# Hymba layer: sliding-window attention and gated linear attention with output projection

A Trainium2 kernel in Tile, and a series of changes to it. Each change is traced through the code, then its result is given.

The kernel walks the sequence in super-blocks of 1024 tokens, each with a gated-linear-attention phase, an attention phase and an output phase. Weight slabs are taken in the order of the list `order`, loaded by `w_load`, and split by `w_split` into a high and a low float32r part, so that `gemm` accumulates three products per contraction slab in PSUM. The generators `unit`, `tail` and the `side` functions are advanced by `tick` between matmuls, and evacuations are deferred through `defer`. Activations live in 61 slots of tag `u`, larger scratch tiles in four slots of tag `t`, and the linear-attention score tiles `CN0` and `CN1` in PSUM tiles of one bank each. Tile supplies the semaphores and gives each tile its slot at its first write.

## The inputs

The reference program's inputs, by name, type and shape:

~~~text
x: float32 [1, 2048, 1024]
p: float32 [1, 1, 2048, 256]
ln_in_g: float32 [1024]
ln_in_b: float32 [1024]
w_in: float32 [1, 1024, 3600]
w_gla_gate: float32 [1, 16, 256]
b_gla_gate: float32 [1, 256]
rel_bias: float32 [1, 8, 257]
gla_norm_g: float32 [1, 4, 128]
w_out: float32 [1, 1024, 1024]
w_ple: float32 [1, 256, 1024]
w_ple_gate: float32 [1, 1024, 1024]
b_ple_gate: float32 [1, 1024]
ln_g: float32 [1, 1024]
ln_b: float32 [1, 1024]
~~~

## The kernel

This version passes the check below. Parts that the changes do not touch are left out, as marked.

~~~python
import heapq
from contextlib import ExitStack
import numpy as np
import concourse.bacc as bacc
import concourse.bass as bass
import concourse.tile as tile
from concourse import mybir
from concourse._compat import with_exitstack
from concourse.bass_utils import run_bass_kernel_spmd
import concourse._compat as _compat
def _quiet(msg, *args, **kwargs):
    kwargs.pop("level", None)
_compat.warn_once_per_call_stack = _quiet
_compat.log.warn_once_per_call_stack = _quiet
try:
    bass.log.warn_once_per_call_stack = _quiet
except Exception:
    pass
F32 = mybir.dt.float32
F32R = mybir.dt.float32r
I32 = mybir.dt.int32
AF = mybir.ActivationFunctionType
OP = mybir.AluOpType
AX = mybir.AxisListType
NEG = -1e30
ALPHA = 2.0 ** 0.25
NU = 61
DELAY = 1
LN_EPS = 1e-5
RMS_EPS = 1e-6
TAU_INV = 1.0 / 16.0
QSCALE = 0.125
@with_exitstack
def hymba_layer_kernel(
    ctx: ExitStack,
    tc: tile.TileContext,
    x: bass.AP,
    p: bass.AP,
    wi: bass.AP,
    wv: bass.AP,
    wo: bass.AP,
# ... lines 42 to 48 left out
):
    nc = tc.nc
    seq = x.shape[0]
    NSB = seq // 1024
    base = ctx.enter_context(tc.tile_pool(name="base", bufs=1))
    pool_w = ctx.enter_context(tc.tile_pool(name="pool_w", bufs=8))
    pool_r = ctx.enter_context(tc.tile_pool(name="pool_r", bufs=2))
    pool_u = ctx.enter_context(tc.tile_pool(name="pool_u", bufs=NU))
    pool_p = ctx.enter_context(tc.tile_pool(name="pool_p", bufs=5))
    pool_t = ctx.enter_context(tc.tile_pool(name="pool_t", bufs=4))
    small = ctx.enter_context(tc.tile_pool(name="small", bufs=4))
    dram = ctx.enter_context(tc.tile_pool(name="dram", bufs=1, space=bass.MemoryType.DRAM))
    pproj = ctx.enter_context(tc.tile_pool(name="pproj", bufs=2, space=bass.MemoryType.PSUM))
    ptp = ctx.enter_context(tc.tile_pool(name="ptp", bufs=1, space=bass.MemoryType.PSUM))
    def U(name, dt=F32):
        return pool_u.tile([128, 512], dt, name=name, tag="u")
# ... lines 65 to 68 left out
    def defer(n, fn, heap=pend):
        clock["n"] += 1
        heapq.heappush(heap, (clock["t"] + n, clock["n"], fn))
    def run_pend(limit, heap=pend):
        while heap and heap[0][0] <= limit:
            heapq.heappop(heap)[2]()
    def step(sd):
        try:
            w = next(sd["gen"])
            sd["due"] += (1 if w is None else w) * sd["scale"]
            sd["done"] += 1
            if sd["done"] == sd["limit"]:
                sd["over"] = True
        except StopIteration:
            sd["over"] = True
    def tick():
        clock["t"] += 1
        run_pend(clock["t"])
        run_pend(clock["t"], lazy)
        for sd in list(sides):
            while not sd["over"] and sd["due"] <= clock["t"]:
                step(sd)
    def set_side(gen, scale=1.0, delay=0.0, limit=None, carry=False):
        sides.append({"gen": gen, "scale": scale, "due": clock["t"] + 1 + delay, "done": 0,
                      "limit": limit, "over": False, "carry": carry})
    def end_sides(every=False):
        for sd in list(sides):
            while not sd["over"] and (every or not sd["carry"]):
                step(sd)
        sides[:] = [sd for sd in sides if not sd["over"]]
    def end_pend():
        run_pend(1 << 60)
# ... lines 101 to 103 left out
    ident = base.tile([128, 128], F32, name="ident")
    anti = base.tile([128, 128], F32, name="anti")
    jp = U("jp", I32)[:, 0:128]
    nc.gpsimd.iota(jp, pattern=[[1, 128]], base=0, channel_multiplier=-1)
    nc.gpsimd.tensor_scalar(ident, jp, 0.0, None, op0=OP.is_equal)
    nc.vector.tensor_scalar(anti, jp, 0.0, None, op0=OP.is_lt)
    nc.vector.memset(anti[64:128, 0:64], 0.0)
    vecs = base.tile([128, 30], F32, name="vecs")
# ... lines 112 to 114 left out
    hbpg = base.tile([128, 8], F32, name="hbpg")
    nc.vector.tensor_scalar(hbpg, vecs[:, 16:24], 0.5, None, op0=OP.mult)
    nhalf = base.tile([128, 8], F32, name="nhalf")
    nc.vector.memset(nhalf, -0.5)
    state = [[base.tile([128, 128], F32, name=f"st{s}_{i}") for i in range(2)] for s in range(2)]
    for s in range(2):
        nc.vector.memset(state[s][0], 0.0)
    wgt = base.tile([128, 256], F32R, name="wgt")
    def copy_split(src, hi, lo, lo_eng):
        nc.vector.tensor_copy(hi, src)
        lo_eng.tensor_tensor(lo, src, hi.bitcast(F32), op=OP.subtract)
    def rstd_of(var, eps, n):
        v1 = small.tile([128, 4], F32, name="v1")
        nc.vector.tensor_scalar(v1[:, :n], var, eps, None, op0=OP.add)
        r = small.tile([128, 4], F32, name="rstd")
        nc.gpsimd.tensor_tensor(r[:, :n], v1[:, :n], nhalf[:, :n], op=OP.pow)
        return r
    def x_load(sb, g, blocks=range(4)):
        xs = []
        for b in blocks:
            t0 = sb * 1024 + g * 512 + b * 128
            xs.append([U("x"), U("x")])
            for hf in range(2):
                nc.sync.dma_start(xs[-1][hf], x[t0:t0 + 128, hf * 512:(hf + 1) * 512])
        return xs
    def pair_stat(sts):
        mv = small.tile([128, 2, 2], F32, name="bmv2")
        for b, st in enumerate(sts):
            nc.vector.bn_aggr(mv[:, b, :], st)
        return mv, rstd_of(mv[:, :, 1], LN_EPS, 2)
    def pair_nm(mv, r):
        nm = small.tile([128, 2], F32, name="nmr2")
        nc.vector.scalar_tensor_tensor(nm, mv[:, :, 0], -1.0, r[:, 0:2], op0=OP.mult, op1=OP.mult)
        return nm
    def x_stat(xs, blocks):
        sts = []
        for b in blocks:
            st = small.tile([128, 2, 6], F32, name="bst")
            for i, h in enumerate(xs[b]):
                nc.vector.bn_stats(st[:, i, :], h)
            sts.append(st)
            yield
        mr = pair_stat(sts)
        yield
        nm = pair_nm(*mr)
        yield mr[1], nm
    def x_half(t, r, nm, b, eng):
        if eng is nc.scalar:
            nc.scalar.activation(t, t, AF.Identity, bias=nm[:, b:b + 1], scale=r[:, b:b + 1])
        else:
            eng.tensor_scalar(t, t, r[:, b:b + 1], nm[:, b:b + 1], op0=OP.mult, op1=OP.add)
    def x_norm(xs, on_act=False):
        for b in range(4):
            st = small.tile([128, 2, 6], F32, name="bst")
            for i, h in enumerate(xs[b]):
                nc.vector.bn_stats(st[:, i, :], h)
            mv = small.tile([128, 2], F32, name="bmv")
            nc.vector.bn_aggr(mv, st)
            r = rstd_of(mv[:, 1:2], LN_EPS, 1)
            yield
            if on_act:
                nm = small.tile([128, 1], F32, name="nmr")
                nc.vector.scalar_tensor_tensor(nm, mv[:, 0:1], -1.0, r[:, 0:1], op0=OP.mult, op1=OP.mult)
            for t in xs[b]:
                if on_act:
                    nc.scalar.activation(t, t, AF.Identity, bias=nm, scale=r[:, 0:1])
                else:
                    nc.vector.tensor_scalar(t, t, mv[:, 0:1], r[:, 0:1], op0=OP.subtract, op1=OP.mult)
            yield
    def ln_T(g, xs, pst, blocks=range(4)):
        c0 = blocks[0] * 128
        c = slice(c0, c0 + 128 * len(blocks))
        for k in range(8):
            ps = pst()
            for b in blocks:
                nc.tensor.transpose(ps[:, b * 128:(b + 1) * 128],
                                    xs[b][k // 4][:, (k % 4) * 128:(k % 4 + 1) * 128], ident)
            t = U("t")
            nc.scalar.activation(t[:, c], ps[:, c], AF.Identity, bias=lnb[:, k:k + 1], scale=lng[:, k:k + 1])
            if c0 == 0:
                hT_hi[k][g] = U("hh", F32R)
                hT_lo[k][g] = U("hl", F32R)
            copy_split(t[:, c], hT_hi[k][g][:, c], hT_lo[k][g][:, c],
                       nc.vector if k % 2 or len(blocks) < 4 else nc.gpsimd)
            yield
    order = []
    wt = {}
    def w_tile(pool, dt, i, name, tag="w"):
        n = order[i].shape[1] * order[i].shape[2]
        return pool.tile([128, 1088], dt, name=name, tag=tag)[:, 0:n].rearrange(
            "p (k c) -> p k c", c=order[i].shape[2])
    def w_load(i, pool=pool_r, tag="r"):
        if i >= len(order) or i in wt:
            return
        wt[i] = w_tile(pool, F32, i, "wraw", tag)
        nc.sync.dma_start(wt[i], order[i])
    def w_split(i, part=None):
        if i not in wt or isinstance(wt[i], tuple) and len(wt[i]) == 2:
            return
        if part != "lo":
            raw = wt[i]
            hi = w_tile(pool_w, F32R, i, "whi")
            if part == "act":
                nc.scalar.activation(hi, raw, AF.Copy)
            else:
                nc.vector.tensor_copy(hi, raw)
            wt[i] = (raw, hi, None)
        if part in (None, "lo"):
            raw, hi, _ = wt[i]
            lo = w_tile(pool_w, F32R, i, "wlo")
            nc.gpsimd.tensor_tensor(lo, raw, hi.bitcast(F32), op=OP.subtract)
            wt[i] = (hi, lo)
    def w_next(i):
        w_split(i)
        w_load(i + 2)
    def w_done(i):
        del wt[i]
        defer(DELAY, lambda: w_next(i + 4), lazy)
    def gemm(i, ks, c0, rhs, evac, last, cols=slice(0, 512), ps=None, lo_last=False):
        w_split(i)
        hi, lo = wt[i]
        if ps is None:
            ps = pproj.tile([128, 512], F32, name="proj")
        n = 3 * ks
        j = 0
        job = [[(k, hi, 0), (k, hi, 1), (k, lo, 0)] for k in range(ks)]
        if lo_last:
            job = [j[:2] for j in job] + [j[2:] for j in job]
        for k, l, m in sum(job, []):
            nc.tensor.matmul(ps[:, cols], lhsT=l[:, c0 + k, :], rhs=rhs(k)[m][:, cols],
                             start=(j == 0), stop=(j == n - 1))
            j += 1
# ... lines 247 to 250 left out
        if evac:
            defer(1, lambda: evac(ps))
    def h_rhs(g):
        return lambda k: (hT_hi[k][g], hT_lo[k][g])
    AQ, AK, AV, AG, GQ, GK, GV, GG = 0, 4, 8, 12, 16, 18, 20, 24
    for sb in range(NSB):
        order += [wv[0], wv[1], wi[GQ], wi[GK]]
        order += [wi[GV + 2], wi[GV + 3], wi[GQ + 1], wi[GK + 1]]
        order += [wi[GG], wi[GG + 1]]
        for h in range(4):
            order += [wi[AK + h], wi[AV + h], wi[AQ + h], wi[AG + h]]
        order += [wi[GG + 2], wi[GG + 3]]
        order += [wo[s] for s in range(8)]
        for g in range(2):
            order += [wple[0], wple[1]] + [wpg[s] for s in range(8)]
    cur = [0]
    def take(n):
        c = cur[0]
        cur[0] += n
        return list(range(c, c + n))
    def load_rows():
        rows = []
        for i in range(2):
            for hf in range(2):
                t = pool_p.tile([128, 640], F32, name="rows", tag="p")
                nc.sync.dma_start(t[:, 0:512], bass.AP(
                    tensor=lnrow.tensor, offset=lnrow.offset + i * 1024 + hf * 512,
                    ap=[[0, 128], [1, 512]]))
                rows.append(t[:, 0:512])
        return rows
    def ln_store(sb, g, b, hf, y, rows, eng, mul=None):
        (mul or nc.vector).tensor_tensor(y, y, rows[hf], op=OP.mult)
        eng.tensor_tensor(y, y, rows[2 + hf], op=OP.add)
        ln_put(sb, g, b, hf, y)
    def ln_put(sb, g, b, hf, y):
        t0 = sb * 1024 + g * 512 + b * 128
        nc.sync.dma_start(out[t0:t0 + 128, hf * 512:(hf + 1) * 512], y)
    def ln_out(sb, g, rows, ys, pst):
        for b in range(4):
            st = small.tile([128, 2, 6], F32, name="bst")
            pss = []
            for hf in range(2):
                ps = pst()
                for k in range(4):
                    nc.tensor.transpose(ps[:, k * 128:(k + 1) * 128],
                                        ys[hf * 4 + k][:, b * 128:(b + 1) * 128], ident)
                nc.vector.bn_stats(st[:, hf, :], ps)
                pss.append(ps)
                yield
            mv = small.tile([128, 2], F32, name="bmv")
            nc.vector.bn_aggr(mv, st)
            nm = small.tile([128, 1], F32, name="nmu")
            nc.vector.tensor_scalar(nm, mv[:, 0:1], -1.0, None, op0=OP.mult)
            y = [U("ysb"), U("ysb")]
            for hf in range(2):
                nc.scalar.activation(y[hf], pss[hf], AF.Identity, bias=nm)
            r = rstd_of(mv[:, 1:2], LN_EPS, 1)
            yield
            yield
# ... lines 310 to 315 left out
    def ln_last(sb, g, rows, ys, pst):
        st = [small.tile([128, 8, 6], F32, name="bst8") for _ in range(4)]
        y = [[U("ysb"), U("ysb")] for _ in range(4)]
        pss = {}
        def part(b, ks, ps):
            c = lambda k: slice(k % 4 * 128, k % 4 * 128 + 128)
            for k in ks:
                nc.tensor.transpose(ps[:, c(k)], ys[k][:, b * 128:(b + 1) * 128], ident)
            for k in ks:
                nc.vector.bn_stats(st[b][:, k, :], ps[:, c(k)])
        sc = {}
        def scale(b0):
            mv, r = pair_stat(st[b0:b0 + 2])
            nm = pair_nm(mv, r)
            for b in range(2):
                sc[b0 + b] = mv[:, b, 0:1], r[:, b:b + 1], nm[:, b:b + 1]
        def fin(b, hf, eng, mul=None):
            src = pss[b] if hf else y[b][0]
            nc.scalar.activation(y[b][hf], src, AF.Identity, bias=sc[b][2], scale=sc[b][1])
            ln_store(sb, g, b, hf, y[b][hf], rows, eng, mul)
        def fin_v(b, hf):
            src = pss[b] if hf else y[b][0]
            t = y[b][hf]
            nc.vector.scalar_tensor_tensor(t, src, sc[b][0], rows[hf], op0=OP.subtract, op1=OP.mult)
            nc.vector.scalar_tensor_tensor(t, t, sc[b][1], rows[2 + hf], op0=OP.mult, op1=OP.add)
            ln_put(sb, g, b, hf, t)
# ... lines 342 to 376 left out
    def silu_evac(ps, k, g, first):
        t = U("t")
        nc.scalar.activation(t, ps, AF.Tanh, scale=0.5)
        if first:
            mix[k][g] = U("mix")
            nc.vector.scalar_tensor_tensor(mix[k][g], t, 1.0, ps, op0=OP.add, op1=OP.mult)
        else:
            nc.vector.scalar_tensor_tensor(t, t, 1.0, ps, op0=OP.add, op1=OP.mult)
            nc.vector.scalar_tensor_tensor(mix[k][g], t, 0.5, mix[k][g], op0=OP.mult, op1=OP.mult)
    Fd = dram.tile([8, 128, 768], F32, name="relrows")
    khist = dram.tile([4, 2, 128, 512], F32, name="khist")
    vhist = dram.tile([4, 2, 128, 512], F32, name="vhist")
    def rel_load():
        ext = pool_t.tile([128, 6, 256], F32, name="ext", tag="t").rearrange("p a b -> p (a b)")[0:8, 0:768]
        nc.sync.dma_start(ext[:, 511:767], relr[:, 0:256])
        return ext
    def rel_rows(ext):
        nc.vector.memset(ext[:, 767:768], 0.0)
        nc.vector.tensor_copy(ext[:, 0:511], ext[:, 511:512].to_broadcast([8, 511]))
        nc.scalar.dma_start(Fd, ext[:, None, :].to_broadcast([8, 128, 768]))
    def gla_phase(sb):
        es = ExitStack()
        gps = es.enter_context(tc.tile_pool(name="glaps", bufs=1, space=bass.MemoryType.PSUM))
# ... lines 400 to 404 left out
        ps_tp = lambda: ptp.tile([128, 512], F32, name="tp")
        ps_kv = lambda: gps.tile([128, 512], F32, name="kvp")
        ins = {}
        def ev_q(u):
            def ev(ps):
                ins[u, "q"] = U("gq")
                nc.scalar.activation(ins[u, "q"], ps, AF.Copy, scale=QSCALE)
            return ev
        def ev_k(u):
            def ev(ps):
                ins[u, "k"] = U("gk")
                nc.scalar.activation(ins[u, "k"], ps, AF.Copy)
            return ev
        def gemm_v(i, u, b0, lo_last=False, last=False):
# ... lines 419 to 422 left out
            W = [wt[i + n] if nw > 256 else [t.rearrange("p (k a) c -> p k (a c)", a=2) for t in wt[i + n]]
# ... lines 424 to 429 left out
            for b in (b0, b0 + 1):
                if nw > 256 or b == b0:
                    ps = pproj.tile([128, 512], F32, name="proj")
# ... lines 433 to 437 left out
                for n, (k, h, m) in enumerate(job):
                    nc.tensor.matmul(ps[:, c0:c0 + nw], lhsT=h[k][g][:, b * 128:(b + 1) * 128],
                                     rhs=W[k // 4][m][:, k % 4, :], start=(n == 0), stop=(n == 23))
                    j += 1
                    if j % 8 == 0:
                        tick()
                if nw > 256:
                    defer(1, lambda ps=ps, b=b: ev_vg(ps, u, b))
            if last:
                w_done(i)
                w_done(i + 1)
            if nw == 256:
                v = ins[u, "v"][b0 // 2].rearrange("p b c -> p (b c)")
                defer(1, lambda: nc.scalar.activation(v, ps, AF.Copy))
        def ev_vg(ps, u, b):
            v, gl = ins[u, "v"][b // 2][:, b % 2, :], ins[u, "g"]
            nc.scalar.activation(v, ps[:, 0:256], AF.Copy)
            nc.scalar.activation(gl[:, b * 16:b * 16 + 16], ps[:, 256:272], AF.Copy)
            if b == 3:
                defer(3, lambda: ev_g(u % 2, gl))
        def ev_g(g, gl):
            p2 = ps_kv()
            for b in range(4):
                nc.tensor.transpose(p2[0:16, b * 128:(b + 1) * 128], gl[:, b * 16:b * 16 + 16], ident)
            hl = glrT[g]
            nc.scalar.activation(hl[0:16, :], p2[0:16, :], AF.Copy)
            nc.scalar.activation(hl[64:80, :], p2[0:16, :], AF.Copy)
            nc.vector.tensor_tensor(hl[32:48, :], p2[0:16, :], hl[0:16, :].bitcast(F32), op=OP.subtract)
        def state_split(s, i):
            for h in range(2):
                r, c = slice(64 * h, 64 * h + 64), slice(128 * h, 128 * h + 128)
                copy_split(state[s][i][r, :], sd[i][0][r, c], sd[i][1][r, c], nc.vector)
        def unit(s, g):
            u = 2 * s + g
            q, k = ins.pop((u, "q")), ins.pop((u, "k"))
            v = ins.pop((u, "v"))
            eL, en, L, qf, qn, kf, kd, qp = (U(n) for n in ("eL", "en", "L", "qf", "qn", "kf", "kd", "qp"))
            c8 = lambda t: t.rearrange("p (c t) -> p c t", t=64)
            c42 = lambda t: t.rearrange("p (b c t) -> p b c t", c=2, t=64)
            z = ps_kv()
            nc.tensor.matmul(z, lhsT=wgt[:, s * 128:(s + 1) * 128], rhs=glrT[g], start=True, stop=True)
            bg = bgate[:, s:s + 1]
            yield 1
            nc.scalar.activation(eL, z, AF.Abs, bias=bg)
            nc.scalar.activation(eL, eL, AF.Exp, scale=-1.0)
            vh = [U("gvh", F32R).rearrange("p (b c) -> p b c", c=256) for _ in range(2)]
            vl = [U("gvl", F32R).rearrange("p (b c) -> p b c", c=256) for _ in range(2)]
            for i in range(2):
                copy_split(v[i], vh[i], vl[i], nc.gpsimd)
            nc.vector.tensor_scalar(en, z, bg, 0.0, op0=OP.add, op1=OP.min)
            yield 2
            nc.scalar.activation(eL, eL, AF.Ln, bias=1.0)
            yield 2.2
            nc.vector.tensor_tensor(en, en, eL, op=OP.subtract)
            nc.vector.tensor_tensor_scan(L, mask, en, 0.0, OP.mult, OP.add)
            yield 1.5
            nc.scalar.activation(eL, L, AF.Exp, scale=TAU_INV)
            nc.scalar.activation(en, L, AF.Exp, scale=-TAU_INV)
            Le = c42(L)[:, :, :, 63]
            W = small.tile([128, 4, 2], F32, name="W")
            nc.vector.tensor_tensor(W[:, :, 0], Le[:, :, 0], Le[:, :, 1], op=OP.add)
            nc.vector.tensor_copy(W[:, :, 1], Le[:, :, 1])
            dA = small.tile([128, 4, 2], F32, name="dA")
            yield 1.2
            kn = pool_t.tile([128, 6, 256], F32, name="kn", tag="t").rearrange(
                "p a b -> p (a b)")[:, 0:768].rearrange("p (b a t) -> p b a t", b=4, a=3)
            nc.gpsimd.tensor_tensor(c42(kd), W[:, :, :, None].to_broadcast([128, 4, 2, 64]), c42(L),
                                    op=OP.subtract)
            nc.vector.tensor_tensor(kn[:, :, 1, :], Le[:, :, 0:1].to_broadcast([128, 4, 64]),
                                    c42(L)[:, :, 0, :], op=OP.subtract)
            nc.scalar.activation(dA[:, :, 0], W[:, :, 0], AF.Exp, scale=TAU_INV)
            nc.scalar.activation(dA[:, :, 1], Le[:, :, 0], AF.Exp, scale=TAU_INV)
            nc.vector.tensor_tensor(qf, q, eL, op=OP.mult)
            yield 1.5
            nc.scalar.activation(kn[:, :, 1, :], kn[:, :, 1, :], AF.Exp, scale=TAU_INV)
            nc.scalar.activation(kd, kd, AF.Exp, scale=TAU_INV)
            nc.vector.tensor_tensor(kn[:, :, 0:3:2, :], c42(k), c42(en), op=OP.mult)
            nc.gpsimd.tensor_tensor(qn, q, en, op=OP.mult)
            yield 1.5
            nc.vector.tensor_tensor(kn[:, :, 1, :], kn[:, :, 1, :], c42(k)[:, :, 0, :], op=OP.mult)
            nc.vector.tensor_tensor(kd, kd, k, op=OP.mult)
            nc.gpsimd.tensor_tensor(kf, k, eL, op=OP.mult)
            yield 1.5
            nc.vector.tensor_copy(c42(qp)[:, :, 0, :], c42(qf)[:, :, 0, :])
            nc.vector.tensor_tensor(c42(qp)[:, :, 1, :], c42(qf)[:, :, 1, :],
                                    dA[:, :, 1:2].to_broadcast([128, 4, 64]), op=OP.mult)
            qs = U("qsh", F32R), U("qsl", F32R)
            copy_split(qp, *qs, nc.gpsimd)
            if g == 0:
                state_split(s, 0)
            p2 = ps_kv()
            for b in range(4):
                nc.tensor.transpose(p2[:, b * 128:(b + 1) * 128], kd[:, b * 128:(b + 1) * 128], ident)
            kdT = U("kdTh", F32R), U("kdTl", F32R)
            nc.scalar.activation(kdT[0], p2, AF.Copy)
            nc.vector.tensor_tensor(kdT[1], p2, kdT[0].bitcast(F32), op=OP.subtract)
            yield 2
            def scores(bp):
                CN = [gps.tile([128, 4, 128], F32, name=f"CN{h}") for h in range(2)]
                for bb in range(2):
                    b = 2 * bp + bb
                    for a in range(2):
                        for h in range(2):
                            r = slice(64 * h, 64 * h + 64)
                            t0 = b * 128 + a * 64
                            nc.tensor.matmul(CN[h][:, bb, a * 64:a * 64 + 64],
                                             lhsT=kn[r, b, a:a + 2, :].rearrange("p a t -> p (a t)"),
                                             rhs=qf[r, t0:t0 + 64], start=True, stop=True)
                    for h in range(2):
                        r = slice(64 * h, 64 * h + 64)
                        nc.tensor.matmul(CN[h][:, 2 + bb, :], lhsT=kf[r, b * 128:(b + 1) * 128],
                                         rhs=qn[r, b * 128:(b + 1) * 128], start=True, stop=True)
                for h in range(2):
                    A = att[bp][:, h]
                    nc.scalar.activation(A[0:64], CN[h][0:64, 0:2], AF.Copy)
                    nc.scalar.activation(A[64:128, :, 64:128], CN[h][64:128, 0:2, 64:128], AF.Copy)
                    nc.vector.copy_predicated(A, antib, CN[h][:, 2:4])
            def mid(bp):
                for bb in range(2):
                    b = 2 * bp + bb
                    so, sn = state[s][b % 2], state[s][(b + 1) % 2]
                    kvp = ps_kv()[:, 0:256]
                    for m, (i, w) in enumerate(((0, vh), (0, vl), (1, vh))):
                        nc.tensor.matmul(kvp, lhsT=kdT[i][:, b * 128:(b + 1) * 128], rhs=w[bp][:, bb, :],
                                         start=(m == 0), stop=(m == 2))
                    sh, sl = sd[b % 2]
                    for m, (i, w) in enumerate(((0, sh), (0, sl), (1, sh))):
                        nc.tensor.matmul(O[bp][:, 2 * bb:2 * bb + 2, :].rearrange("p h d -> p (h d)"),
                                         lhsT=qs[i][:, b * 128:(b + 1) * 128], rhs=w, start=(m == 0), stop=False)
                    for h in range(2):
                        nc.tensor.matmul(O[bp][:, 2 * bb + h, :], lhsT=att[bp][:, h, bb, :],
                                         rhs=v[bp][:, bb, h * 128:(h + 1) * 128], start=False, stop=(h == 1))
                    for h in range(2):
                        r = slice(64 * h, 64 * h + 64)
                        nc.vector.scalar_tensor_tensor(sn[r, :], so[r, :], dA[r, b, 0:1],
                                                       kvp[r, h * 128:(h + 1) * 128], op0=OP.mult, op1=OP.add)
                    if g == 0 or b < 3:
                        state_split(s, (b + 1) % 2)
                    yield
# ... lines 577 to 580 left out
            O = [gps.tile([128, 4, 128], F32, name=f"O{h}") for h in range(2)]
            for bp in range(2):
                yield from mid(bp)
            set_side(tail(s, g, O), carry=True)
        def tail(s, g, O):
            sq = [U(f"sq{h}").rearrange("p (b d) -> p b d", b=4) for h in range(2)]
# ... lines 587 to 590 left out
            for h in range(2):
                ss = small.tile([128, 4], F32, name="ss")
                nc.vector.tensor_reduce(ss, sq[h], axis=AX.X, op=OP.add)
                nc.vector.tensor_scalar(ss, ss, 1.0 / 128.0, None, op0=OP.mult)
                rs.append(rstd_of(ss, RMS_EPS, 4))
            yield 3
            for h in range(2):
# ... lines 598 to 600 left out
            for h in range(2):
                p2 = gps.tile([128, 4, 128], F32, name=f"O{h}").rearrange("p a b -> p (a b)")
                for b in range(4):
                    nc.tensor.transpose(p2[:, b * 128:(b + 1) * 128], sq[b // 2][:, b % 2 * 2 + h, :], ident)
                mix[4 + 2 * s + h][g] = U("mix")
                nc.scalar.activation(mix[4 + 2 * s + h][g], p2, AF.Copy,
                                     scale=gnorm[:, 2 * s + h:2 * s + h + 1])
                yield 2
# ... lines 609 to 611 left out
        def four(idx, s, g):
            u = 2 * s + g
            for b0 in (0, 2):
                gemm_v(idx[0], u, b0, last=(g == 1 and b0 == 2))
            gemm(idx[2], 8, 0, h_rhs(g), ev_q(u), g == 1)
            gemm(idx[3], 8, 0, h_rhs(g), ev_k(u), g == 1)
        def head(idx):
            names = ("O0", "O1", "tp")
            n = [0]
            def bank():
                n[0] += 1
                m = names[n[0] % 3]
                return ps_tp() if m == "tp" else gps.tile([128, 4, 128], F32, name=m).rearrange(
                    "p a b -> p (a b)")
            pss = [gps.tile([128, 4, 128], F32, name=f"CN{i}").rearrange("p a b -> p (a b)")
                    for i in range(2)]
            lo, hi = slice(0, 256), slice(256, 512)
            E = mybir.EngineType
            xs = edge["x0"]
            def side():
                yield from ln_T(0, xs, bank, range(2, 4))
                for b0 in (0, 2):
                    for v in x_stat(edge["x"], (b0, b0 + 1)):
                        pass
                    yield
                    for b in range(2):
                        for hf in range(2):
                            x_half(edge["x"][b0 + b][hf], *v, b, nc.scalar)
                    yield
                wgr = gate.pop()
                for r in (0, 32, 64):
                    r = slice(r, r + 16)
                    nc.vector.tensor_copy(wgt[r, :], wgr[r, :])
                nc.vector.tensor_tensor(wgt[r, :], wgr[r, :], wgt[r, :].bitcast(F32), op=OP.subtract)
                rel_rows(edge.pop("ext"))
                for _ in ln_T(1, edge["x"], bank):
                    yield 2
            with tc.manual_schedule(engines={E.DVE, E.Activation, E.Pool}):
                st = x_stat(xs, (0, 1))
                for _ in range(3):
                    next(st)
                w_split(0, "hi")
                v = next(st)
                w_split(0, "lo")
                for hf, b, eng in ((0, 0, nc.scalar), (0, 1, nc.vector), (1, 0, nc.vector), (1, 1, nc.scalar)):
                    x_half(xs[b][hf], *v, b, eng)
                w_split(1, "act")
                w_split(1, "lo")
                for _ in ln_T(0, xs, bank, range(0, 2)):
                    pass
                w_split(2, "act")
                w_split(2, "lo")
                for v in x_stat(xs, (2, 3)):
                    pass
                w_split(3, "act")
                for hf, b, eng in ((0, 0, nc.scalar), (0, 1, nc.vector), (1, 0, nc.vector), (1, 1, nc.scalar)):
                    x_half(xs[2 + b][hf], *v, b, eng)
                w_split(3, "lo")
                w_load(4)
                w_load(5)
                set_side(side(), delay=8, scale=0.9)
                gemm_v(idx[0], 0, 0, True)
                for m in (2, 3):
                    gemm(idx[m], 8, 0, h_rhs(0), None, False, lo, pss[m - 2], True)
                gemm_v(idx[0], 0, 2)
                for m in (2, 3):
                    gemm(idx[m], 8, 0, h_rhs(0), (ev_q, ev_k)[m - 2](0), False, hi, pss[m - 2])
                end_sides()
                end_pend()
        turn = [0]
        def ps_any():
            turn[0] += 1
            return gps.tile([128, 4, 128], F32, name=("CN0", "CN1", "O0", "O1")[turn[0] % 4]).rearrange(
                "p a b -> p (a b)")
        yield ps_any
        if sb:
            four(a, 0, 0)
        else:
            head(a)
        mask = U("smask")
        nc.gpsimd.memset(mask, 1.0)
        nc.gpsimd.memset(mask.rearrange("p (c t) -> p c t", t=64)[:, :, 0:1], 0.0)
        sd = []
        for i in range(2):
            t = U("sd", F32R)
            nc.gpsimd.memset(t.bitcast(F32), 0.0)
            sd.append((t[:, 0:256], t[:, 256:512]))
            t = U(f"att{i}")
            nc.gpsimd.memset(t, 0.0)
            att.append(t.rearrange("p (h b t) -> p h b t", h=2, b=2))
        end_sides()
        end_pend()
        set_side(unit(0, 0))
        four(a, 0, 1)
# ... lines 706 to 716 left out
        for n in range(2):
            for g in range(2):
                gemm(gg[n], 8, 0, h_rhs(g),
                     lambda ps, n=n, g=g: silu_evac(ps, 4 + n, g, False), g == 1)
        end_sides()
        end_pend()
        def close():
            end_sides(True)
            es.close()
        edge["close"] = close
    def attn_phase(sb):
        es = ExitStack()
        aps = None
        Q = {}
        K = {}
        V = {}
        def ev_q(pr, g):
            def ev(ps):
                qh = [U("qh", F32R), U("qh", F32R)]
                ql = [U("ql", F32R), U("ql", F32R)]
                for h in range(2):
                    r = slice(64 * h, 64 * h + 64)
                    for d in (h, 1 - h):
                        o = slice(64 * d, 64 * d + 64)
                        nc.scalar.activation(qh[h][o, :], ps[r, :], AF.Copy, scale=QSCALE)
                    for d in (h, 1 - h):
                        o = slice(64 * d, 64 * d + 64)
                        nc.vector.scalar_tensor_tensor(ql[h][o, :], ps[r, :], QSCALE,
                                                       qh[h][r, :].bitcast(F32),
# ... lines 746 to 748 left out
        def ev_k(pr, g):
            def ev(ps):
                for h in range(2):
                    K[pr, g, h] = t = U("k", F32R)
                    r = slice(64 * h, 64 * h + 64)
                    o = slice(64 - 64 * h, 128 - 64 * h)
                    nc.scalar.activation(t[r, :], ps[r, :], AF.Copy)
                    nc.vector.tensor_tensor(t[o, :], ps[r, :], t[r, :].bitcast(F32), op=OP.subtract)
                    if g == 1 and sb + 1 < NSB:
                        nc.sync.dma_start(khist[pr, h], t.bitcast(F32))
            return ev
        def ev_v(pr, g):
            def ev(ps):
                t = U("t")
                nc.scalar.activation(t, ps, AF.Copy)
                def tr():
                    p2 = ptp.tile([128, 512], F32, name="tp")
# ... lines 766 to 779 left out
        def hist(pr, h):
            if sb == 0:
                return
            for d, name, src in ((K, "k", khist), (V, "v", vhist)):
                d[pr, -1, h] = t = U(name, F32R)
                nc.sync.dma_start(t.bitcast(F32), src[pr, h])
        bias = {}
        def load_bias(pr, h):
            f = Fd[:]
            bias[pr, h] = t = pool_p.tile([128, 640], F32, name="bias", tag="p")
            nc.gpsimd.memset(t[64:128, 0:64], NEG)
            nc.gpsimd.memset(t[0:64, 576:640], NEG)
            for r0 in (0, 64):
                nc.sync.dma_start(t[r0:r0 + 64, r0:r0 + 576], bass.AP(
                    tensor=f.tensor, offset=f.offset + (2 * pr + h) * 128 * 768 + 127 + r0 * 768,
                    ap=[[767, 64], [1, 576]]))
# ... lines 796 to 801 left out
        def blk(n):
            pr, g, h, qp, a = steps[n]
            i = sb * 8 + g * 4 + 2 * qp + a
            return i, min(i, 4) + 1
        def S(n):
# ... lines 807 to 811 left out
            ps = aps.tile([128, 1024], F32, name="S")
# ... lines 813 to 826 left out
            P = pool_p.tile([128, 640], F32, name="P", tag="p")
            s4 = small.tile([128, 4], F32, name="s4")
# ... lines 829 to 835 left out
        def norm(n):
            ncol = blk(n)[1] * 128
            P, s4 = st[n]
            nc.vector.reciprocal(s4[:, 3:4], s4[:, 2:3])
            nc.gpsimd.tensor_scalar(P[:, :ncol], P[:, :ncol], s4[:, 3:4], 1.0,
                                    op0=OP.mult, op1=OP.mult)
        def T(n):
            a = steps[n][4]
            i, nkb = blk(n)
            P, _ = st.pop(n)
            if a == 0:
                pts[n // 2] = (pool_t.tile([128, 6, 256], F32R, name="PTh", tag="t"),
                               pool_t.tile([128, 6, 256], F32R, name="PTl", tag="t"))
# ... lines 849 to 852 left out
            for b0 in range(0, nkb, 3):
                nb = min(3, nkb - b0)
                ps = aps.tile([128, 3, 128], F32, name="PT", bufs=2)
# ... lines 856 to 861 left out
        def PV(n):
# ... lines 863 to 865 left out
            if qp == 0:
                pvs[pr, g, h] = aps.tile([128, 512], F32, name="PV")
# ... lines 868 to 881 left out
        def fold(pr, g, h):
            pv = pvs.pop((pr, g, h))
            if h == 0:
                att[pr, g] = U("pvt")
            t = att[pr, g]
            r, o = slice(64 * h, 64 * h + 64), slice(64 - 64 * h, 128 - 64 * h)
            nc.scalar.activation(t[r, :], pv[o, :], AF.Copy)
            nc.vector.tensor_tensor(t[r, :], pv[r, :], t[r, :], op=OP.add)
            if h == 1:
                nc.vector.scalar_tensor_tensor(mix[pr][g], t, 0.5, mix[pr][g],
                                               op0=OP.mult, op1=OP.mult)
                del att[pr, g]
        def attn():
            N = len(steps)
# ... lines 896 to 913 left out
        for pr in range(4):
            idx = take(4)
            for g in range(2):
# ... lines 917 to 929 left out
                if aps is None:
                    edge.pop("close")()
                    aps = es.enter_context(tc.tile_pool(name="attnps", bufs=1, space=bass.MemoryType.PSUM))
# ... lines 933 to 945 left out
    def mix_split(g):
        for k in (4, 5, 0, 1, 2, 3, 6, 7):
            mh[k][g] = U("mh", F32R)
            if g == 1 and k < 4:
                ml[k][g] = pool_p.tile([128, 640], F32R, name="mlp", tag="p")[:, 0:512]
            else:
                ml[k][g] = U("ml", F32R)
            copy_split(mix[k][g], mh[k][g], ml[k][g], nc.gpsimd if k % 2 else nc.vector)
            yield
    edge = {}
    def out_phase(sb):
        es = ExitStack()
        ops = es.enter_context(tc.tile_pool(name="outps", bufs=1, space=bass.MemoryType.PSUM))
        ps_tq = lambda: ops.tile([128, 512], F32, name="tq", bufs=3)
# ... lines 960 to 962 left out
        def p_T(g):
            big = lambda name, dt: pool_t.tile([128, 6, 256], dt, name=name, tag="t")
# ... lines 965 to 981 left out
        def ev_r(s, g):
            def ev(ps):
                t = U("t")
                nc.vector.scalar_tensor_tensor(t, hT_hi[s][g].bitcast(F32), ALPHA, ps,
                                               op0=OP.mult, op1=OP.add)
                nc.vector.scalar_tensor_tensor(t, hT_lo[s][g].bitcast(F32), ALPHA, t,
                                               op0=OP.mult, op1=OP.add)
                nc.scalar.activation(hT_hi[s][g], t, AF.Copy)
                nc.vector.tensor_tensor(hT_lo[s][g], t, hT_hi[s][g].bitcast(F32), op=OP.subtract)
            return ev
        def ev_ple(s):
            def ev(ps):
                ple[s] = U("ple")
                nc.scalar.activation(ple[s], ps, AF.Copy)
            return ev
        def r_sum(s, g):
            y = ys[g][s] = U("y")
            nc.gpsimd.tensor_tensor(y, hT_hi[s][g].bitcast(F32), hT_lo[s][g].bitcast(F32), op=OP.add)
        def ev_y(s, g, cols=slice(0, 512)):
            def ev(ps):
                t = U("t")[:, cols]
# ... lines 1003 to 1026 left out
        for g in range(2):
# ... lines 1028 to 1032 left out
                def side():
                    yield from p_T(1)
                    if nxt:
                        yield from x_norm(xs, True)
                set_side(side(), scale=3)
            else:
                rows = load_rows()
                def side():
                    if nxt:
                        yield from ln_T(0, xs, ps_tq)
                        edge["x"] = x_load(sb + 1, 1)
                    yield from ln_out(sb, 0, rows, ys[0], ps_tq)
                    if nxt:
                        yield from x_norm(edge["x"], True)
                set_side(side(), scale=1.0 if nxt else 1.1)
                if not nxt:
                    bank = lambda n: ptp.tile([128, 512], F32, name="tp") if n else ps_tq()
# ... lines 1050 to 1081 left out
            def side(ps_tp=ps_any):
                yield from ln_T(1, edge["x"], ps_tp)
                yield from ln_out(*edge["out"], ps_tp)
# ... lines 1085 to 1089 left out
_INS = ["x", "p", "wi", "wv", "wo", "wpg", "wple", "vec", "lnrow", "relr", "wgate"]
# ... lines 1091 to 1093 left out
    def slabs(w):
        k, n = w.shape
        return c(w.reshape(k // 128, 128, n // 128, 128).transpose(2, 1, 0, 3))
# ... lines 1097 to 1116 left out
def build(ins, body):
    nc = bacc.Bacc("TRN2", target_bir_lowering=False, num_devices=1)
    args = [nc.dram_tensor(f"in_{n}_dram", ins[n].shape, mybir.dt.from_np(ins[n].dtype),
                           kind="ExternalInput").ap() for n in _INS]
    seq = ins["x"].shape[0]
    o = nc.dram_tensor("out_0_dram", (seq, 1024), F32, kind="ExternalOutput").ap()
    with tile.TileContext(nc) as tc:
        body(tc, *args, o)
    nc.finalize()
    return nc
def kernel(**inputs):
    ins = _layout(inputs)
    nc = build(ins, hymba_layer_kernel)
    r = run_bass_kernel_spmd(nc, [{f"in_{n}_dram": ins[n] for n in _INS}], core_ids=[0])
    return r.results[0]["out_0_dram"].reshape(1, -1, 1024)
~~~

## The check

Each version is built for the chip and then run in the instruction-level simulator with its race detector on. The run must end, and the outputs must be finite and agree with the reference within bounds. A version can fail by a data race (a PSUM bank conflict among them), a semaphore race, a deadlock, NaN or inf, wrong values, a read of memory that it has not written, or a refusal by the build. The simulator fills memory that was never written with NaN and refuses most reads of bytes that still belong to an earlier tile. Tile gives a tile its slot at its first write; tiles of one tag take their slots in the order in which the code first writes them, while other ready work may be reordered; a deadlock over slots is found when the kernel is built.

## Change 1, to the kernel above

This one passes the check and is taken as given; a later change starts from it.

~~~diff
--- before.py
+++ after.py
@@ -507,7 +507,12 @@
                                     c42(L)[:, :, 0, :], op=OP.subtract)
             nc.scalar.activation(dA[:, :, 0], W[:, :, 0], AF.Exp, scale=TAU_INV)
             nc.scalar.activation(dA[:, :, 1], Le[:, :, 0], AF.Exp, scale=TAU_INV)
-            nc.vector.tensor_tensor(qf, q, eL, op=OP.mult)
+            for i in range(2):
+                for h in range(2):
+                    r, c = slice(64 * h, 64 * h + 64), slice(256 * i, 256 * i + 256)
+                    nc.vector.tensor_tensor(qd[i][r, :, h, :], q[r, c].rearrange("p (b t) -> p b t", b=2),
+                                            eL[r, c].rearrange("p (b t) -> p b t", b=2), op=OP.mult)
+            nc.gpsimd.tensor_tensor(qf, q, eL, op=OP.mult)
             yield 1.5
             nc.scalar.activation(kn[:, :, 1, :], kn[:, :, 1, :], AF.Exp, scale=TAU_INV)
             nc.scalar.activation(kd, kd, AF.Exp, scale=TAU_INV)
@@ -692,7 +697,11 @@
         nc.gpsimd.memset(mask, 1.0)
         nc.gpsimd.memset(mask.rearrange("p (c t) -> p c t", t=64)[:, :, 0:1], 0.0)
         sd = []
+        qd = []
         for i in range(2):
+            t = U("qd")
+            nc.gpsimd.memset(t, 0.0)
+            qd.append(t.rearrange("p (b h t) -> p b h t", b=2, h=2))
             t = U("sd", F32R)
             nc.gpsimd.memset(t.bitcast(F32), 0.0)
             sd.append((t[:, 0:256], t[:, 256:512]))
~~~

## Change 2, to the kernel above

~~~diff
--- before.py
+++ after.py
@@ -26,6 +26,7 @@
 ALPHA = 2.0 ** 0.25
 NU = 61
 DELAY = 1
+NL = 2
 LN_EPS = 1e-5
 RMS_EPS = 1e-6
 TAU_INV = 1.0 / 16.0
@@ -257,8 +258,8 @@
         order += [wv[0], wv[1], wi[GQ], wi[GK]]
         order += [wi[GV + 2], wi[GV + 3], wi[GQ + 1], wi[GK + 1]]
         order += [wi[GG], wi[GG + 1]]
-        for h in range(4):
-            order += [wi[AK + h], wi[AV + h], wi[AQ + h], wi[AG + h]]
+        for h in (0, 2):
+            order += [wi[n + h] for n in (AK, AV, AV + 1, AQ, AG, AK + 1, AQ + 1, AG + 1)]
         order += [wi[GG + 2], wi[GG + 3]]
         order += [wo[s] for s in range(8)]
         for g in range(2):
~~~

The change defines `NL` and regroups the attention slabs in `order` from four per head pair into two runs of eight. Two things are to be checked: whether each `idx` that `attn_phase` gets from `take(4)` still names the K, V, Q and G slabs its gemms expect, and whether the `w_load`, `w_split` and `w_done` sequence still has every slab in `wt` when it is used.

`attn_phase` is untouched: it runs `for pr in range(4):` with `idx = take(4)`, and `take` hands out consecutive positions of `order`. The kernel's loop put `wi[AK + h], wi[AV + h], wi[AQ + h], wi[AG + h]` there. With `AQ, AK, AV, AG` equal to 0, 4, 8, 12, `pr` 0 had `wi` slabs 4, 8, 0, 12 and `pr` 1 had 5, 9, 1, 13.

The new first run of eight is 4, 8, 9, 0, 12, 5, 1, 13. So `pr` 0 now takes 4, 8, 9, 0: its query position holds the value slab of the next pair, and its gate position holds the query slab. `pr` 1 takes 12, 5, 1, 13: a gate slab stands for keys and a key slab for values. The run for `h` = 2 shifts in the same way.

`w_load`, `w_split` and `w_done` work on the index `i` alone, and 16 slabs are still appended, so every index is loaded and later positions do not move. All are slabs of `wi`, so nothing is refused. The gemms multiply by the wrong matrices.

Verdict: it gives wrong values.

Result: the version gave wrong values.

~~~text
output 0 (1, 2048, 1024): relative error 3.383e-01 (under 2e-2 is asked for); farthest at (0, 1417, 413): -1.2950009107589722 for 4.344490051269531
~~~

## Change 3, to the kernel above

~~~diff
--- before.py
+++ after.py
@@ -533,25 +533,24 @@
             nc.vector.tensor_tensor(kdT[1], p2, kdT[0].bitcast(F32), op=OP.subtract)
             yield 2
             def scores(bp):
-                CN = [gps.tile([128, 4, 128], F32, name=f"CN{h}") for h in range(2)]
+                C, N = [gps.tile([128, 2, 2, 128], F32, name=f"CN{i}") for i in range(2)]
                 for bb in range(2):
                     b = 2 * bp + bb
                     for a in range(2):
-                        for h in range(2):
-                            r = slice(64 * h, 64 * h + 64)
-                            t0 = b * 128 + a * 64
-                            nc.tensor.matmul(CN[h][:, bb, a * 64:a * 64 + 64],
-                                             lhsT=kn[r, b, a:a + 2, :].rearrange("p a t -> p (a t)"),
-                                             rhs=qf[r, t0:t0 + 64], start=True, stop=True)
+                        nc.tensor.matmul(C[:, bb, a, :],
+                                         lhsT=kn[:, b, a:a + 2, :].rearrange("p a t -> p (a t)"),
+                                         rhs=qd[bp][:, bb, :, a * 64:a * 64 + 64], start=True, stop=True)
                     for h in range(2):
                         r = slice(64 * h, 64 * h + 64)
-                        nc.tensor.matmul(CN[h][:, 2 + bb, :], lhsT=kf[r, b * 128:(b + 1) * 128],
+                        nc.tensor.matmul(N[:, bb, h, :], lhsT=kf[r, b * 128:(b + 1) * 128],
                                          rhs=qn[r, b * 128:(b + 1) * 128], start=True, stop=True)
+                C = C.rearrange("p b a (h t) -> p b a h t", h=2)
                 for h in range(2):
                     A = att[bp][:, h]
-                    nc.scalar.activation(A[0:64], CN[h][0:64, 0:2], AF.Copy)
-                    nc.scalar.activation(A[64:128, :, 64:128], CN[h][64:128, 0:2, 64:128], AF.Copy)
-                    nc.vector.copy_predicated(A, antib, CN[h][:, 2:4])
+                    A4 = A.rearrange("p b (a t) -> p b a t", a=2)
+                    nc.scalar.activation(A4[0:64], C[0:64, :, :, h, :], AF.Copy)
+                    nc.scalar.activation(A4[64:128, :, 1, :], C[64:128, :, 1, h, :], AF.Copy)
+                    nc.vector.copy_predicated(A, antib, N[:, :, h, :])
             def mid(bp):
                 for bb in range(2):
                     b = 2 * bp + bb
@@ -692,7 +691,11 @@
         nc.gpsimd.memset(mask, 1.0)
         nc.gpsimd.memset(mask.rearrange("p (c t) -> p c t", t=64)[:, :, 0:1], 0.0)
         sd = []
+        qd = []
         for i in range(2):
+            t = U("qd")
+            nc.gpsimd.memset(t, 0.0)
+            qd.append(t.rearrange("p (b h t) -> p b h t", b=2, h=2))
             t = U("sd", F32R)
             nc.gpsimd.memset(t.bitcast(F32), 0.0)
             sd.append((t[:, 0:256], t[:, 256:512]))
~~~

The change makes `scores` use full-height matmuls with `qd` as moving operand, regroups the PSUM tiles into `C` and `N`, and allocates two zeroed `qd` tiles. Two things are to be checked: whether `qd[bp]` holds the current unit's per-head `q*eL` when the `C` matmuls read it, and whether the `C` and `N` views copied into `att` pick the right head, block and half.

`qd` is cleared by `nc.gpsimd.memset(t, 0.0)`, and the diff adds no further write to it; `unit` still puts `q` times `eL` into `qf` only. The `C` matmuls would multiply by zeros. That is a fault of values, which only the comparison after the run can show.

The `C` and `N` views index block, half and head consistently, and each `C` matmul uses all 128 rows. The `N` matmuls do not: `kf[r, ...]` and `qn[r, ...]` stand on rows 0 to 63 for `h` = 0 and on rows 64 to 127 for `h` = 1, two row tiles of the array. Both write 128 fp32 columns on all 128 partitions of `N`, whose 2*2*128 fp32 fill one 2 KiB bank. The kernel gave each head its own tile, `CN[h]`.

The two follow each other on the PE with no wait between them. The Trainium skill's page "PSUM — Partial Sum Buffer" says that two row tiles of one tiling mode writing one bank and quadrant collide, with an error from four columns up. The pair at `bb` = 0 meets this in the first `scores` call.

Verdict: it fails with a data race.

Result: the version failed with a data race.

~~~text
PsumBankConflict: PSUM bank conflict (core 0): PE WRITE(CN1_930) and the earlier PE WRITE(CN1_930) both use PSUM bank 4, partitions 0-31, and nothing orders them: the earlier instruction is PE instruction #384 and engine PE is only synchronized with PE instructions through #369. PSUM collision: two Tensor Engine matmuls from different row tiles (stationary operands at SBUF partitions 0 and 64, tiling mode 64x128) write the same PSUM bank quadrant (partitions 0-127 and 0-127) without ordering. The PE array runs different row tiles of one tiling mode concurrently; on trn2 this is NRT error 1004 (PSUM_COLLISION) at 4 or more fp32 columns per matmul and silently wrong sums at 1-2 columns. Order the two with a semaphore wait, or put them on different banks. (neuron-cc's scheduler fences such pairs, in a pass concourse does not run; Tile serializes the accesses to each PSUM bank.)
[cut]
~~~

## Change 4, on top of change 1

~~~diff
--- before.py
+++ after.py
@@ -538,25 +538,24 @@
             nc.vector.tensor_tensor(kdT[1], p2, kdT[0].bitcast(F32), op=OP.subtract)
             yield 2
             def scores(bp):
-                CN = [gps.tile([128, 4, 128], F32, name=f"CN{h}") for h in range(2)]
+                C, N = [gps.tile([128, 2, 2, 128], F32, name=f"CN{i}") for i in range(2)]
                 for bb in range(2):
                     b = 2 * bp + bb
                     for a in range(2):
-                        for h in range(2):
-                            r = slice(64 * h, 64 * h + 64)
-                            t0 = b * 128 + a * 64
-                            nc.tensor.matmul(CN[h][:, bb, a * 64:a * 64 + 64],
-                                             lhsT=kn[r, b, a:a + 2, :].rearrange("p a t -> p (a t)"),
-                                             rhs=qf[r, t0:t0 + 64], start=True, stop=True)
+                        nc.tensor.matmul(C[:, bb, a, :],
+                                         lhsT=kn[:, b, a:a + 2, :].rearrange("p a t -> p (a t)"),
+                                         rhs=qd[bp][:, bb, :, a * 64:a * 64 + 64], start=True, stop=True)
                     for h in range(2):
                         r = slice(64 * h, 64 * h + 64)
-                        nc.tensor.matmul(CN[h][:, 2 + bb, :], lhsT=kf[r, b * 128:(b + 1) * 128],
+                        nc.tensor.matmul(N[:, bb, h, :], lhsT=kf[r, b * 128:(b + 1) * 128],
                                          rhs=qn[r, b * 128:(b + 1) * 128], start=True, stop=True)
+                C = C.rearrange("p b a (h t) -> p b a h t", h=2)
                 for h in range(2):
                     A = att[bp][:, h]
-                    nc.scalar.activation(A[0:64], CN[h][0:64, 0:2], AF.Copy)
-                    nc.scalar.activation(A[64:128, :, 64:128], CN[h][64:128, 0:2, 64:128], AF.Copy)
-                    nc.vector.copy_predicated(A, antib, CN[h][:, 2:4])
+                    A4 = A.rearrange("p b (a t) -> p b a t", a=2)
+                    nc.scalar.activation(A4[0:64], C[0:64, :, :, h, :], AF.Copy)
+                    nc.scalar.activation(A4[64:128, :, 1, :], C[64:128, :, 1, h, :], AF.Copy)
+                    nc.vector.copy_predicated(A, antib, N[:, :, h, :])
             def mid(bp):
                 for bb in range(2):
                     b = 2 * bp + bb
~~~

The change makes `scores` compute `C` with full-height matmuls against `qd` and places both heads' `N` products in one PSUM tile. Two things are to be checked: whether `qd[bp]` holds `q*eL` in each head's own rows and zero in the others at every read, and whether the half-height matmuls sharing `N`, and the strided `C` and `N` reads, deliver each head's scores intact.

The version it starts from writes `qd[i][r, :, h, :]` on the Vector engine from columns `256 * i` onward, so `qd[bp][:, bb]` is block `2 * bp + bb`. Rows 0 to 63 are written only for `h` = 0 and rows 64 to 127 only for `h` = 1; the other quarters keep the zeros of the memset. A 128-row contraction therefore sums one head's 64 rows, and Tile orders these writes before the PE reads. The first place holds.

For `N` the loop `for h in range(2):` remains. At `bb` = 0 the first matmul takes `kf[r, ...]` and `qn[r, ...]` on rows 0 to 63, the second on rows 64 to 127. Their outputs, `N[:, 0, 0, :]` and `N[:, 0, 1, :]`, are 128 columns each in a tile of 512 fp32, one 2 KiB bank, on the same 128 partitions.

The Trainium skill's page "TensorE: Matmul & The Clock Gate" has matmuls in different row groups run concurrently, starting about 4 ns apart. No wait separates these two, so both write the same bank and quadrants at once: an unordered PSUM collision.

Verdict: it fails with a data race.

Result: the version failed with a data race.

~~~text
PsumBankConflict: PSUM bank conflict (core 0): PE WRITE(CN1_934) and the earlier PE WRITE(CN1_934) both use PSUM bank 4, partitions 0-31, and nothing orders them: the earlier instruction is PE instruction #384 and engine PE is only synchronized with PE instructions through #369. PSUM collision: two Tensor Engine matmuls from different row tiles (stationary operands at SBUF partitions 0 and 64, tiling mode 64x128) write the same PSUM bank quadrant (partitions 0-127 and 0-127) without ordering. The PE array runs different row tiles of one tiling mode concurrently; on trn2 this is NRT error 1004 (PSUM_COLLISION) at 4 or more fp32 columns per matmul and silently wrong sums at 1-2 columns. Order the two with a semaphore wait, or put them on different banks. (neuron-cc's scheduler fences such pairs, in a pass concourse does not run; Tile serializes the accesses to each PSUM bank.)
[cut]
~~~

## Change 5, to the kernel above

~~~diff
--- before.py
+++ after.py
@@ -471,7 +471,12 @@
             u = 2 * s + g
             q, k = ins.pop((u, "q")), ins.pop((u, "k"))
             v = ins.pop((u, "v"))
-            eL, en, L, qf, qn, kf, kd, qp = (U(n) for n in ("eL", "en", "L", "qf", "qn", "kf", "kd", "qp"))
+            eL, en, L, qf, kf, kd, qp = (U(n) for n in ("eL", "en", "L", "qf", "kf", "kd", "qp"))
+            b3 = lambda t: t.rearrange("p (b t) -> p b t", b=4)
+            def heads(dst, e, eng):
+                for h in range(2):
+                    r = slice(64 * h, 64 * h + 64)
+                    eng.tensor_tensor(dst[r, :, h, :], b3(q)[r], b3(e)[r], op=OP.mult)
             c8 = lambda t: t.rearrange("p (c t) -> p c t", t=64)
             c42 = lambda t: t.rearrange("p (b c t) -> p b c t", c=2, t=64)
             z = ps_kv()
@@ -507,12 +512,13 @@
                                     c42(L)[:, :, 0, :], op=OP.subtract)
             nc.scalar.activation(dA[:, :, 0], W[:, :, 0], AF.Exp, scale=TAU_INV)
             nc.scalar.activation(dA[:, :, 1], Le[:, :, 0], AF.Exp, scale=TAU_INV)
-            nc.vector.tensor_tensor(qf, q, eL, op=OP.mult)
+            heads(qd[0], eL, nc.vector)
+            nc.gpsimd.tensor_tensor(qf, q, eL, op=OP.mult)
             yield 1.5
             nc.scalar.activation(kn[:, :, 1, :], kn[:, :, 1, :], AF.Exp, scale=TAU_INV)
             nc.scalar.activation(kd, kd, AF.Exp, scale=TAU_INV)
             nc.vector.tensor_tensor(kn[:, :, 0:3:2, :], c42(k), c42(en), op=OP.mult)
-            nc.gpsimd.tensor_tensor(qn, q, en, op=OP.mult)
+            heads(qd[1], en, nc.gpsimd)
             yield 1.5
             nc.vector.tensor_tensor(kn[:, :, 1, :], kn[:, :, 1, :], c42(k)[:, :, 0, :], op=OP.mult)
             nc.vector.tensor_tensor(kd, kd, k, op=OP.mult)
@@ -533,25 +539,22 @@
             nc.vector.tensor_tensor(kdT[1], p2, kdT[0].bitcast(F32), op=OP.subtract)
             yield 2
             def scores(bp):
-                CN = [gps.tile([128, 4, 128], F32, name=f"CN{h}") for h in range(2)]
+                C, N = [gps.tile([128, 2, 2, 128], F32, name=f"CN{i}") for i in range(2)]
                 for bb in range(2):
                     b = 2 * bp + bb
                     for a in range(2):
-                        for h in range(2):
-                            r = slice(64 * h, 64 * h + 64)
-                            t0 = b * 128 + a * 64
-                            nc.tensor.matmul(CN[h][:, bb, a * 64:a * 64 + 64],
-                                             lhsT=kn[r, b, a:a + 2, :].rearrange("p a t -> p (a t)"),
-                                             rhs=qf[r, t0:t0 + 64], start=True, stop=True)
-                    for h in range(2):
-                        r = slice(64 * h, 64 * h + 64)
-                        nc.tensor.matmul(CN[h][:, 2 + bb, :], lhsT=kf[r, b * 128:(b + 1) * 128],
-                                         rhs=qn[r, b * 128:(b + 1) * 128], start=True, stop=True)
+                        nc.tensor.matmul(C[:, bb, a, :],
+                                         lhsT=kn[:, b, a:a + 2, :].rearrange("p a t -> p (a t)"),
+                                         rhs=qd[0][:, b, :, a * 64:a * 64 + 64], start=True, stop=True)
+                    nc.tensor.matmul(N[:, bb].rearrange("p h t -> p (h t)"), lhsT=kf[:, b * 128:(b + 1) * 128],
+                                     rhs=qd[1][:, b].rearrange("p h t -> p (h t)"), start=True, stop=True)
+                C = C.rearrange("p b a (h t) -> p b a h t", h=2)
                 for h in range(2):
                     A = att[bp][:, h]
-                    nc.scalar.activation(A[0:64], CN[h][0:64, 0:2], AF.Copy)
-                    nc.scalar.activation(A[64:128, :, 64:128], CN[h][64:128, 0:2, 64:128], AF.Copy)
-                    nc.vector.copy_predicated(A, antib, CN[h][:, 2:4])
+                    A4 = A.rearrange("p b (a t) -> p b a t", a=2)
+                    nc.scalar.activation(A4[0:64], C[0:64, :, :, h, :], AF.Copy)
+                    nc.scalar.activation(A4[64:128, :, 1, :], C[64:128, :, 1, h, :], AF.Copy)
+                    nc.vector.copy_predicated(A, antib, N[:, :, h, :])
             def mid(bp):
                 for bb in range(2):
                     b = 2 * bp + bb
@@ -692,7 +695,11 @@
         nc.gpsimd.memset(mask, 1.0)
         nc.gpsimd.memset(mask.rearrange("p (c t) -> p c t", t=64)[:, :, 0:1], 0.0)
         sd = []
+        qd = []
         for i in range(2):
+            t = pool_t.tile([128, 6, 256], F32, name="qd", tag="t").rearrange("p a b -> p (a b)")[:, 0:1024]
+            nc.gpsimd.memset(t, 0.0)
+            qd.append(t.rearrange("p (b h t) -> p b h t", b=4, h=2))
             t = U("sd", F32R)
             nc.gpsimd.memset(t.bitcast(F32), 0.0)
             sd.append((t[:, 0:256], t[:, 256:512]))
~~~

The change replaces `qn` with two zeroed per-head `qd` tiles from `pool_t`, fills them through `heads`, and runs all `scores` matmuls at full height. Two things are to be checked: whether the four slots of tag `t` can serve both `qd` tiles beside `kn` and that tag's other users, and whether each `qd` keeps zeros outside its head's rows while units overwrite the rest.

Both `qd` tiles are allocated once per `gla_phase` and held to the last `scores`. Beside them `unit` asks for one `kn`, so three of the four `t` slots are in use and one is left for a following unit's `kn`. `ext` was read by `rel_rows` inside `head`, whose `end_sides()` comes before the `qd` memsets; `PTh` and `PTl` belong to `attn_phase`, `big` to `out_phase`. Tag `u` loses a tile per unit, `qn`.

`heads` writes `dst[r, :, h, :]`: rows 0 to 63 for `h` = 0, rows 64 to 127 for `h` = 1. The opposite quarters are written by the memset alone and stay zero through every unit, while Tile orders each overwrite behind earlier PE reads.

`qd[0]` gets `q` times `eL`, `qd[1]` gets `q` times `en`. With zero rows, a 128-row contraction yields one head's sum per 64 columns of `C` and per 128 columns of `N`. Every operand spans all 128 rows, so no two row tiles share a bank. `C[0:64, :, :, h, :]` and `N[:, :, h, :]` select that head, and `qf` still carries the full product into `qp`.

Verdict: it passes the check.

Result: the version passed the check.

## Change 6, to the kernel above

~~~diff
--- before.py
+++ after.py
@@ -647,14 +647,18 @@
                 for _ in ln_T(1, edge["x"], bank):
                     yield 2
             with tc.manual_schedule(engines={E.DVE, E.Activation, E.Pool}):
-                st = x_stat(xs, (0, 1))
-                for _ in range(3):
-                    next(st)
-                w_split(0, "hi")
-                v = next(st)
-                w_split(0, "lo")
-                for hf, b, eng in ((0, 0, nc.scalar), (0, 1, nc.vector), (1, 0, nc.vector), (1, 1, nc.scalar)):
-                    x_half(xs[b][hf], *v, b, eng)
+                st = [x_stat(xs, (b,)) for b in range(2)]
+                for _ in range(2):
+                    next(st[0])
+                next(st[1])
+                r, nm = next(st[0])
+                next(st[1])
+                x_half(xs[0][0], r, nm, 0, nc.scalar)
+                x_half(xs[0][1], r, nm, 0, nc.vector)
+                r, nm = next(st[1])
+                x_half(xs[1][0], r, nm, 0, nc.scalar)
+                x_half(xs[1][1], r, nm, 0, nc.vector)
+                w_split(0)
                 w_split(1, "act")
                 w_split(1, "lo")
                 for _ in ln_T(0, xs, bank, range(0, 2)):
@@ -692,7 +696,11 @@
         nc.gpsimd.memset(mask, 1.0)
         nc.gpsimd.memset(mask.rearrange("p (c t) -> p c t", t=64)[:, :, 0:1], 0.0)
         sd = []
+        qd = []
         for i in range(2):
+            t = pool_t.tile([128, 6, 256], F32, name="qd", tag="t").rearrange("p a b -> p (a b)")[:, 0:1024]
+            nc.gpsimd.memset(t, 0.0)
+            qd.append(t.rearrange("p (b h t) -> p b h t", b=4, h=2))
             t = U("sd", F32R)
             nc.gpsimd.memset(t.bitcast(F32), 0.0)
             sd.append((t[:, 0:256], t[:, 256:512]))
~~~

The change splits the first two blocks' `x_stat` in `head` into one-block generators, moves `w_split(0)` after the normalisation, and allocates two zeroed `qd` tiles from `pool_t`. Two things are to be checked: whether every column of `bmv2` that `pair_stat` and `pair_nm` read has been written when `sts` holds one block, and whether tag `t` has slots for both `qd` tiles beside its other users.

`x_stat(xs, (b,))` appends one entry to `sts` at its first `next` and calls `pair_stat(sts)` at its second. `pair_stat` allocates `mv` as `[128, 2, 2]`, named `bmv2`, and its loop runs once, so `bn_aggr` writes `mv[:, 0, :]` and nothing writes `mv[:, 1, :]`.

The return line is unchanged: `rstd_of(mv[:, :, 1], LN_EPS, 2)`. Inside it, `nc.vector.tensor_scalar(v1[:, :n], var, eps, None, op0=OP.add)` reads both columns with `n` = 2, one written and one never written. The second `next(st[0])` reaches this at the start of `head`, before `pair_nm` reads `mv[:, :, 0]` with the same gap. The simulator refuses that read of `bmv2`. On a chip the stray column would do no harm, because every `x_half` on these two blocks passes index 0.

For tag `t`, each `qd` tile has the memset as its only access, and two of them beside `kn` stay within four slots. That place holds, but the program stops earlier, at the half-written `mv`.

Verdict: it reads memory that it has not written, or goes out of bounds.

Result: the version read memory that it had not written, or went out of bounds.

~~~text
RuntimeError: Attempt to read data for sbuf tensor bmv2_168 (id: 42) accessed memory that's partially uninitialized
~~~
